# A change to a kernel

A Trainium2 kernel in raw Bass. Each change is traced through the code before it is run; then its result is given, and at the end why.

## The inputs

From the reference program:

~~~python
D_MODEL = 1024
BATCH = 1
SEQ = 128
DEPTH = 2
DEC_BATCH = 1
DEC_SEQ = 512
PAST_LEN = 256
GRID_W = 64
HEAD_DIM = 64
N_Q_HEADS = 8
N_KV_HEADS = 2
GQA_GROUP = N_Q_HEADS // N_KV_HEADS
ATTN_WIDTH = N_Q_HEADS * HEAD_DIM
KV_WIDTH = N_KV_HEADS * HEAD_DIM
CONV_WIDTH = D_MODEL // 2
CONV_K = 3
POOL_WIDTH = D_MODEL // 2
POOL_WINDOWS = (2, 4, 8, 16)
POOL_GROUP = POOL_WIDTH // len(POOL_WINDOWS)
MIX_WIDTH = CONV_WIDTH + ATTN_WIDTH
EVEN_IN = 3 * CONV_WIDTH + ATTN_WIDTH + 2 * KV_WIDTH
ODD_IN = ATTN_WIDTH + 2 * KV_WIDTH + POOL_WIDTH
EVEN_SPLITS = (CONV_WIDTH, 2 * CONV_WIDTH, 3 * CONV_WIDTH, 3 * CONV_WIDTH + ATTN_WIDTH, 3 * CONV_WIDTH + ATTN_WIDTH + KV_WIDTH)
ODD_SPLITS = (ATTN_WIDTH, ATTN_WIDTH + KV_WIDTH, ATTN_WIDTH + 2 * KV_WIDTH)
Q_BLOCK = 128
WINDOW = 128
D_FF = 2816
N_EXPERTS = 8
TOP_K = 2
D_FF_EXPERT = 1024
ROPE_THETA = 10000.0
EPS = 1e-6
N_EVEN = (DEPTH + 1) // 2
N_ODD = DEPTH // 2
kernel_name = 'hybrid_flow_prefix_trunk'
~~~

The reference program's inputs, by name, type and shape:

~~~text
x_prompt: float32 [1, 128, 1024]
x_sample: float32 [1, 512, 1024]
cache_k: float32 [1, 2, 2, 256, 64]
cache_v: float32 [1, 2, 2, 256, 64]
c: float32 [1, 1024]
c_ctx: float32 [1024]
norm1: float32 [2, 1024]
norm2: float32 [2, 1024]
w_mod: float32 [2, 1024, 6144]
b_mod: float32 [2, 6144]
ev_w_in: float32 [1, 1024, 2304]
ev_conv: float32 [1, 3, 512]
ev_q_norm: float32 [1, 64]
ev_k_norm: float32 [1, 64]
ev_w_out: float32 [1, 1024, 1024]
od_w_in: float32 [1, 1024, 1280]
od_q_norm: float32 [1, 64]
od_k_norm: float32 [1, 64]
od_sink: float32 [1, 8]
od_pool_w: float32 [1, 4, 128, 128]
od_pool_scale: float32 [1, 512]
od_w_out: float32 [1, 1024, 1024]
ffn_w1: float32 [1, 1024, 2816]
ffn_w3: float32 [1, 1024, 2816]
ffn_w2: float32 [1, 2816, 1024]
moe_router: float32 [1, 1024, 8]
moe_router_b: float32 [1, 8]
moe_w1: float32 [1, 8, 1024, 1024]
moe_w3: float32 [1, 8, 1024, 1024]
moe_w2: float32 [1, 8, 1024, 1024]
~~~

## The kernel

This version passes the check below. Parts that the changes do not touch are left out, as marked.

~~~python
from contextlib import ExitStack
import concourse.bass as bass
from concourse import mybir
F32 = mybir.dt.float32
F32R = mybir.dt.float32r
I32 = mybir.dt.int32
U32 = mybir.dt.uint32
ALU = mybir.AluOpType
ACT = mybir.ActivationFunctionType
AX = mybir.AxisListType.X
P = 128
D = 1024
KT = D // P
LAT, CTX = 512, 128
TOK = LAT + CTX
TT = TOK // P
HALF = TOK // 2
PAST = 256
HD = 64
SCALE = HD ** -0.5
EPS = 1e-6
NMOD = 6 * D // P
SLAB = 256
NE = 8
MOD_FIRST = 16
SHIFT_PARTS = ((0, 2), (2, 2), (4, 2), (6, 1), (7, 1))
CAP = 192
SLOT_TILES = ((0, P), (P, CAP - P))
SMALL = P
MORE = -(-(TOK - CAP) // SMALL)
ROUNDS = 1 + MORE
NMORE = MORE * NE
MAX_MORE = (2 * TOK - 2 * (CAP - SMALL)) // SMALL
MAX_ITEMS = NE + MAX_MORE
COLS = 2 * MAX_ITEMS
STEPS_OF_RANK = [CAP + SMALL * r for r in range(MORE)] + [P, -1]
NSTEPS = len(STEPS_OF_RANK)
NEXT_COL = P * COLS - 1
FFN_PARTS = (8, 8, 6)
PADW = 8 + LAT + 16 + CTX + 8
CTX0 = 8 + LAT + 16
NEG = -1e30
# ... lines 43 to 49 stand in the diff
S_FFN = 13
S_MOE = 56
T_IN = (0, 134)
T_ATT = (18, 144)
T_OUT = (58, 184)
T_FFN = 66
T_TOK = 192
T_X = T_TOK + TT
T_MOE = T_X + TT
ITEM_TILES = 16 + 2
ITEM_SLABS = 12
T_W13 = T_MOE + 2
M_NORM = (0, 2, 3, 9)
M_V = (1, 8)
M_POOL = 4
M_LOGIT, M_TURN, M_RANK = 10, 11, 12
S_QKV = (6, 2)
O_ROT = (0, 15)
O_ATT = (5, 20)
P_CONV, P_FFN, P_MOE = 0, 4, 26
_KEPT = [("bmod", 2 * NMOD), ("norm1", 2 * KT), ("norm2", 2 * KT), ("conv", 12),
         ("pscale", 4), ("gain", 4), ("sink", 8), ("rbias", NE), ("edge", 64), ("ident", P), ("ones", P)]
_MIXER = [("kc", 2 * PAST), ("vc", 2 * PAST), ("poolw", 4 * P), ("rot", P), ("heads", 2), ("mprev", P),
          ("mnext", P), ("cos", LAT), ("sin", LAT)]
_ROUTE = [("router", KT * NE), ("upper", P), ("desc", NE), ("thr", NMORE), ("cand", NMORE),
          ("lower", NMORE * NMORE), ("jidx", MAX_MORE * NMORE), ("tok", 2 * TT), ("steps", NSTEPS), ("base", NE * NSTEPS),
          ("first", NE), ("ctx", TT), ("large", NE), ("lower8", NE * NE), ("jidx8", NE * NE)]
def offsets(table):
    out, at = {}, 0
    for name, n in table:
        out[name] = (at, n)
        at += n
    return out, at
KEPT, NKEPT = offsets(_KEPT)
# ... lines 84 to 90 stand in the diff
    out = []
    for b in range(4):
        out.append([(0, PAST, None)])
        for o, mask in ((-1, 0), (0, None), (1, 1)):
            if 0 <= b + o < 4:
# ... lines 96 to 102 stand in the diff
        b = t - PAST // P
        if layer == 0 or b < 0:
            out.append((t, 0, 4, {}))
        else:
            masks = {b + o: m for o, m in ((-1, 0), (1, 1)) if 0 <= b + o < 4}
            out.append((t, max(b - 1, 0), min(b + 2, 4), masks))
    return out
def build(nc, xT_d, kept_d, mixer_d, route_d, iota_d, slots0_d, cond_d, condT_d, wsh_d, wmod_d, ws_d, y_d, newk_d, newv_d, rows_d, slots_d, gates_d):
    with ExitStack() as ctx:
        def sb(name, shape, dt=F32, scope=ctx):
            return scope.enter_context(nc.sbuf_tensor(name, shape, dt))
        def sem(name):
            return ctx.enter_context(nc.semaphore(name))
        xT = sb("xT", [P, KT, TOK])
        raw = [sb(f"raw{i}", [P, 8, SLAB]) for i in range(2)]
        w_hi = [sb(f"w_hi{i}", [P, 8, SLAB], F32R) for i in range(2)]
        w_lo = [sb(f"w_lo{i}", [P, 8, SLAB], F32R) for i in range(2)]
        modraw = [sb(f"modraw{i}", [P, D]) for i in range(2)]
        kept = sb("kept", [P, NKEPT])
        modv = sb("modv", [P, 2 * NMOD, 2])
        gainA = sb("gainA", [P, KT, 2])
        scond = sb("scond", [P, 2, D])
        tmpA = sb("tmpA", [P, 2 * PADW])
        tmpB = sb("tmpB", [P, 2 * PADW])
        def kp(name, a=0, n=None):
            at, full = KEPT[name]
            return kept[:, at + a:at + (full if n is None else a + n)]
        def tA(c, n=TOK):
            return tmpA[:, c * PADW:c * PADW + n]
        def tB(c, n=TOK):
            return tmpB[:, c * PADW:c * PADW + n]
        with ExitStack() as r:
            mod_first = [sb("mod_first0", [P, 8, D], F32, r)]
            with ExitStack() as r2:
                mod_first.append(sb("mod_first1", [P, 8, D], F32, r2))
        with ExitStack() as r:
            h_hi = sb("h_hi", [P, KT, TOK], F32R, r)
            h_lo = sb("h_lo", [P, KT, TOK], F32R, r)
        with ExitStack() as r:
            h32 = sb("h32", [P, KT, TOK], F32, r)
            x_rows = sb("x_rows", [P, TT, D], F32, r)
        with ExitStack() as r:
            sb("h_again", [P, 2 * KT * TOK], F32, r)
            with ExitStack() as r2:
                mix_hi = sb("mix_hi", [P, KT, TOK], F32R, r2)
                mix_lo = sb("mix_lo", [P, KT, TOK], F32R, r2)
                q = sb("q", [P, 4, TOK], F32, r2)
                k = sb("k", [P, TOK], F32, r2)
                v = sb("v", [P, TOK], F32, r2)
            with ExitStack() as r2:
                z_sq = sb("z_sq", [P, 2, TOK], F32, r2)
                dump_in = sb("dump_in", [P, D], F32, r2)
                sb("gap0", [P, KT * TOK - 2 * TOK - D], F32, r2)
                z_rot = sb("z_rot", [P, 2, LAT], F32, r2)
                rstd_wide = sb("rstd_wide", [P, TOK], F32, r2)
                sb("gap1", [P, KT * TOK - 2 * LAT - TOK], F32, r2)
# ... lines 159 to 205 left out
        rows, gate_rows, y = six[:, 0:2], six[:, 2:4], six[:, 4:6]
# ... lines 207 to 248 left out
        zsq_ready, sums_done, root_ready, rstd_ready, spread_done, rotated, k_hi_done = (sem(n) for n in (
            "zsq_ready", "sums_done", "root_ready", "rstd_ready", "spread_done", "rotated", "k_hi_done"))
        pooled, pool_hi, pads_zero = sem("pooled"), sem("pool_hi"), sem("pads_zero")
        pool_step, cached_ready, keys_ready, q_hi_done, q_lo_done, max_ready, max_turned, max_in, sink_in = (sem(n) for n in (
            "pool_step", "cached_ready", "keys_ready", "q_hi_done", "q_lo_done", "max_ready", "max_turned", "max_in", "sink_in"))
# ... lines 254 to 265 left out
        copied, silu_done, gated = sem("copied"), sem("silu_done"), sem("gated")
        block = ctx.enter_context(nc.Block())
        def two(a):
            return a.rearrange("p (h n) -> p h n", h=2)
        def banks(pair):
            return pair[:].rearrange("p (h n) -> p h n", h=2)[:, :, 0:HALF]
        pieces = ((0, HALF, 0), (HALF, LAT, 0), (LAT, TOK, 1))
        def at_bank(a, b):
            return slice(a, b) if b <= HALF else slice(512 + a - HALF, 512 + b - HALF)
        def tiles_after(s):
            for s0, t0 in ((S_OUT[1], T_OUT[1]), (S_IN[1], T_IN[1]), (S_FFN, T_FFN), (S_OUT[0], T_OUT[0]), (0, 0)):
                if s >= s0:
                    return t0 + 2 * (s - s0) + 2
        def half(n, it=0, step=0):
            return n // 2 + it * (step // 2)
        def taken(eng, t, it=0, step=0):
            eng.wait_ge(tile_free[t % 2], half(t, it, step) + 1)
        def items(eng):
            eng.wait_ge(routed, 1)
            return eng.value_load(item_no[0:1, MAX_ITEMS:MAX_ITEMS + 1], min_val=NE - 1, max_val=MAX_ITEMS - 1)
        def each_item(eng, last_item, item):
            with eng.Fori(0, last_item) as j:
                item(j, False)
            item(last_item, True)
        def items_by_size(eng, large, small):
            last_item = items(eng)
            n_large = eng.value_load(item_no[0:1, MAX_ITEMS + 1:MAX_ITEMS + 2], min_val=1, max_val=NE)
            with eng.Fori(0, n_large) as j:
                large(j)
            with eng.Fori(n_large, last_item) as j:
                small(j, False)
            small(last_item, True)
            return last_item
        def slabs_done(j, c):
            return j * ITEM_SLABS + (S_MOE + c + 1)
        def gathered_view(part, x):
            return g_hl[:, 4 * x:4 * x + 4, part].rearrange("p (h k) n -> p h k n", h=2)
        def gather_banks(pair):
            return two(pair[:])[:, :, 0:2 * CAP].rearrange("p h (k n) -> p h k n", k=2)
        def hidden_parts(c, m):
            pair, at = pp[m], 512 * (c % 2)
            return pair[:, at:at + CAP], pair[:, at + CAP:at + 2 * CAP]
        def out_bank(m, sl, n):
            return (popr, pm)[n % 2][0:m, 512 * sl:512 * sl + SLAB]
        def turned_bank(i):
            return popr[:, 512 * (i % 2):512 * (i % 2) + SLAB]
        def norm_row(n):
            return (q[:, 0], q[:, 1], k[:], q[:, 2], q[:, 3])[n]
        def norm_tile(l, n):
            return T_IN[l] + 2 * S_QKV[l] + (0, 1, 2, 4, 5)[n]
        def unit_rows(u):
            g = u % 2
# ... lines 318 to 346 stand in the diff
            sp.dma_start(condT[:], condT_d).then_inc(condT_in, 16)
            def load_scale(b):
                sp.dma_start(mod_first[0][:, 2 * b:2 * b + 2], wmod_d[KT + 2 * b:KT + 2 * b + 2].rearrange("t p k -> p t k")
                             ).then_inc(mod_first_in[b], 16)
            def load_shift(b):
                at, n = SHIFT_PARTS[b]
                sp.dma_start(mod_first[1][:, at:at + n], wsh_d[:, at:at + n]).then_inc(sh_in[b], 16)
            def load_x(b):
                sp.dma_start(xT[:, 4 * b:4 * b + 4], xT_d[:, 4 * b:4 * b + 4]).then_inc(x_halves[b], 16)
            load_shift(0)
            sp.dma_start(scond[:], cond_d).then_inc(cond_in, 16)
            load_scale(0)
            load_shift(1)
            load_scale(1)
            load_x(0)
            load_scale(2)
            load_shift(2)
            load_x(1)
            load_scale(3)
            sp.dma_start(raw[0][:], ws_d[0].rearrange("p (k n) -> p k n", k=8)).then_inc(slab_in[0], 16)
            load_shift(3)
            load_shift(4)
            sp.dma_start(raw[1][:], ws_d[1].rearrange("p (k n) -> p k n", k=8)).then_inc(slab_in[1], 16)
            sp.dma_start(mixer[:], mixer_d).then_inc(mixer_in, 16)
            with sp.Fori(1, S_MOE // 2) as i:
                for c in range(2):
                    sp.wait_ge(w_lo_done, i * 2 + (c - 1))
                    sp.dma_start(raw[c][:], ws_d[bass.ds(i * 2 + c, 1)].rearrange("a p (k n) -> (a p) k n", k=8)
                                 ).then_inc(slab_in[c], 16)
            for c in range(2):
                sp.wait_ge(w_lo_done, S_MOE - 1 + c)
                sp.dma_start(raw[c][:], ws_d[S_MOE + c].rearrange("p (k n) -> p k n", k=8)).then_inc(slab_in[c], 16)
            sp.wait_ge(mod_kept, 5)
            sp.dma_start(raw[3][:], ws_d[S_MOE + 3].rearrange("p (k n) -> p k n", k=8)).then_inc(slab_in[3], 16)
            for t in range(TT):
                taken(sp, T_TOK + t)
                sp.dma_start(rows_d[t * P:(t + 1) * P], tok[:, t]).then_inc(rows_out, 16)
            sp.wait_ge(tile_done, T_X)
            sp.dma_start(raw[2][:], ws_d[S_MOE + 2].rearrange("p (k n) -> p k n", k=8)).then_inc(slab_in[2], 16)
            for t in range(TT):
                taken(sp, T_X + t)
                sp.dma_start(y_d[t * P:(t + 1) * P], x_rows[:, t]).then_inc(x_out, 16)
            for sl in range(2):
                sp.dma_start(y_d[TOK + sl * P:TOK + (sl + 1) * P], x_rows[:, sl]).then_inc(x_out, 16)
            sp.wait_ge(meta_out, 16 * 2 * TT)
            sp.dma_start(slots[:], slots_d.rearrange("(p c) n -> p c n", c=COLS)).then_inc(slots_in, 16)
            last_item = items(sp)
            def load(j, c, e):
                sp.wait_ge(w_lo_done, slabs_done(j, c - 4))
                c %= ITEM_SLABS
                sp.dma_start(raw[c % 4][:], ws_d[bass.ds(e * ITEM_SLABS + (S_MOE + c), 1)].rearrange("a p (k n) -> (a p) k n", k=8)
                             ).then_inc(slab_in[c % 4], 16)
            def item(j, last):
                e = sp.value_load(item_no[0:1, bass.ds(j, 1)], min_val=0, max_val=NE - 1)
                for c in range(4, ITEM_SLABS):
                    load(j, c, e)
                if not last:
                    e = sp.value_load(item_no[0:1, bass.ds(j + 1, 1)], min_val=0, max_val=NE - 1)
# ... lines 405 to 410 left out
        def _(pool):
# ... lines 412 to 429 left out
            def load_mods(a, b):
                with pool.Fori(a, b) as i:
                    for c in range(2):
                        pool.wait_ge(mod_used, i * 4 + 2 * (MOD_FIRST + c - 1))
                        pool.dma_start(modraw[c][:], wmod_d[bass.ds(i * 2 + (MOD_FIRST + c), 1)].rearrange("a p k -> (a p) k")
                                       ).then_inc(mod_in[c], 16)
            def attention(l):
# ... lines 437 to 439 left out
                for g in range(2):
                    rows, others = unit_rows(g)
                    kc = mx("kc", l * PAST, PAST)[rows]
                    alone(G.tensor_copy(keysA[g][rows, 0:PAST], kc))
                    alone(G.tensor_copy(keysB[g][0:HD, 0:PAST], kc))
                    alone(G.tensor_tensor(keysA[g][others, 0:PAST], kc, keysA[g][rows, 0:PAST].bitcast(F32), ALU.subtract))
                    alone(G.memset(keysB[g][HD:HD + 1].bitcast(F32), -1.0))
                    alone(G.memset(vals[g][:, :, others], 1.0))
                    alone(G.tensor_copy(vals[g][:, 0:PAST // P, rows],
                                        mx("vc", l * PAST, PAST).rearrange("p (t n) -> p t n", n=P)[:, :, rows]))
                    alone(G.memset(den_row[HD:HD + 1, g, others], 1.0))
                    G.memset(den_row[HD:HD + 1, g, rows], 0.0).then_inc(out_kept, 1)
                    pool.wait_ge(out_kept, (UNITS + 2) * l + g + 1)
# ... lines 453 to 456 left out
                def unit(u, nu, i):
                    n, out = UNITS * l + u + 1, blocks(att_out(u)[unit_rows(u)[0]])
                    pool.wait_ge(out_ready, i * 2 + n)
                    pool.wait_ge(out_kept, i * 2 + ((UNITS + 2) * l + u + 2))
                    G.tensor_copy(unit_mix(mix_hi, u, i), out).then_inc(out_hi_done, 1)
                    pool.wait_ge(out_hi_done, i * 2 + n)
                    G.tensor_tensor(unit_mix(mix_lo, u, i), out, unit_mix(mix_hi, u, i).bitcast(F32), ALU.subtract
                                    ).then_inc(out_kept, 1)
                units(pool, unit)
# ... lines 466 to 490 left out
            def gather(j):
                for sl, (_, n) in enumerate(SLOT_TILES):
                    pool.indirect_dma_start(rows[0:n, sl], None, rows_d, bass.IndirectOffsetOnAxis(ap=from_row[0:n, sl:sl + 1], axis=0)
                                            ).then_inc(rows_in, 16)
            def item(j, last):
# ... lines 496 to 505 left out
                for sl, (_, n) in enumerate(SLOT_TILES):
                    pool.indirect_dma_start(y_d, bass.IndirectOffsetOnAxis(ap=to_row[0:n, sl:sl + 1], axis=0), y[0:n, sl], None,
# ... lines 508 to 514 left out
            for c in range(2):
                for t in range(TT):
                    pool.indirect_dma_start(slots_d, bass.IndirectOffsetOnAxis(ap=slot_no[:, c * TT + t:c * TT + t + 1], axis=0),
# ... lines 518 to 525 left out
        def _(pe):
# ... lines 527 to 537 left out
            def slab(s, t, b_hi, b_lo, n=TOK, kk=KT, it=0, sstep=0, tstep=0, ready=None, order=range(KT), late=None, hook=None):
                if ready is not None:
                    outs = [tile_slot(t + c, it, tstep) for c in range(2)]
                    pe.wait_ge(w_lo_done, s + 1)
                    for n_k, kt in enumerate(order):
                        ready(kt)
                        for c in range(2):
                            w = (slice(None), kt, slice(c * P, c * P + P))
# ... lines 546 to 549 left out
                for c in range(2):
# ... lines 551 to 554 left out
                    for kt in range(kk):
                        if late is not None and c == 0 and kt >= kk - 2:
                            pe.wait_ge(prod_lo, late - kk + kt + 1)
                        w = (slice(None), kt, slice(c * P, c * P + P))
# ... lines 559 to 612 left out
            def rstd_out(n):
                pe.wait_ge(tok_rstd_wide, n + 1)
                for t in range(TT):
                    at = slice(t * P, (t + 1) * P)
                    last = mm(popr[:, at], tB(0)[:, at], ident, start=True, stop=True)
                last.then_inc(tok_rstd_out, 1)
            def project_in(l):
# ... lines 620 to 631 left out
                parts = ({(1, 0): (sums, 0), (1, 1): (spread_out, 0)},
                         {(0, 0): (sums, 1), (0, 1): (spread_out, 1), (1, 0): (sums, 2), (1, 1): (spread_out, 2)},
                         {(1, 0): (sums, 3), (1, 1): (spread_out, 3)})
                for n in range(3):
                    def hook(c, h):
                        if l == 1 and n == 2 and (c, h) == (0, 1):
                            pool_product(3)
                        if (c, h) in parts[n]:
                            do, x = parts[n][c, h]
# ... lines 641 to 644 left out
            def sums(l, n):
                if 5 * l + n:
                    pe.wait_ge(rotated, 5 * l + n)
# ... lines 648 to 652 left out
                mm(po, mx("rot"), norm_row(n)[:, 0:LAT], start=True, stop=True).then_inc(po_done, 1)
            def spread_out(l, n):
                pe.wait_ge(rstd_ready, 5 * l + n + 1)
                pe.wait_ge(po_free, O_ROT[l] + n + 1)
                for t in range(TT):
                    last = mm(po[:, t * P:(t + 1) * P] if t < LAT // P else prow[:, P:2 * P],
                              rstd_wide[:, t * P:(t + 1) * P], ident, start=True, stop=True)
                last.then_inc(spread_done, 1)
            def pool_product(g):
# ... lines 662 to 664 left out
                for a, b, x in pieces:
                    at = a + (8 if x == 0 else CTX0 - LAT)
# ... lines 667 to 677 left out
            def attention(l):
                pe.wait_ge(cached_ready, l + 1)
                pe.wait_ge(keys_ready, 2 * l + 2)
                pe.wait_ge(rotated, 5 * l + 5)
                pe.wait_ge(pm_free, M_V[l] + 1)
                def max_scores(u, b, i):
                    if b == 0:
                        pe.wait_ge(q_hi_done, i * 4 + 2 * (UNITS * l + u + 1))
# ... lines 686 to 693 left out
                def turn_max(u, i):
                    pe.wait_ge(max_ready, i * 2 + (UNITS * l + u + 1))
                    if l or u:
                        pe.wait_ge(max_in, i * 2 + (UNITS * l + u))
# ... lines 698 to 700 left out
                def scores(u, k, i):
                    t, b0, b1, masks = attn_tiles(l, u)[k]
                    x = key_step(l, u, k)
                    at, keys = slice(b0 * P, b1 * P), slice(t * P, (t + 1) * P)
# ... lines 705 to 707 left out
                    if k == 0:
                        pe.wait_ge(q_lo_done, i * 2 + (UNITS * l + u + 1))
                    mm(bank[:, at], keysA[u % 2][:, keys], qA[u % 2][:, at], start=True, stop=False)
                    if k == 0:
                        pe.wait_ge(max_in, i * 2 + (UNITS * l + u + 1))
# ... lines 713 to 716 left out
                def values(u, k, i):
# ... lines 718 to 726 left out
                    at = slice(b0 * P, b1 * P)
                    mm(po[:, at], vals[u % 2][:, t], probs[x % 3][:, at], start=k == 0 and l == 0, stop=k == len(tiles) - 1
                       ).then_inc(values_done, 1)
                def unit(u, nu, i):
                    n = len(attn_tiles(l, u))
                    for k in range(max(n, 5)):
                        if k < n:
                            scores(u, k, i)
                            if k:
                                values(u, k - 1, i)
                        if nu is not None and 1 <= k <= 4:
                            max_scores(nu, k - 1, i)
                    if nu is not None:
                        turn_max(nu, i)
                    values(u, n - 1, i)
# ... lines 742 to 744 left out
                units(pe, unit)
            def project_out(l):
# ... lines 747 to 750 left out
                def attended(kt):
                    if kt == 0:
                        pe.wait_ge(out_kept, (UNITS + 2) * (l + 1))
# ... lines 754 to 806 left out
            def experts():
# ... lines 808 to 813 left out
                def gather(j, x, t):
                    out = tile_slot(t, j, ITEM_TILES)
                    for kt in range(4):
                        at = kt // 2 * 512 + kt % 2 * CAP
                        for sl, (s0, n) in enumerate(SLOT_TILES):
                            last = nc.tensor.transpose(out[:, at + s0:at + s0 + n], rows[0:n, sl, (4 * x + kt) * P:(4 * x + kt + 1) * P],
                                                       ident[0:n, 0:n])
                    last.then_inc(tile_done, 1)
                def gather_small(j, x, t):
                    out = tile_slot(t, j, ITEM_TILES)
                    for kt in range(4):
                        at = kt // 2 * 512 + kt % 2 * CAP
                        last = nc.tensor.transpose(out[:, at:at + SMALL], rows[:, 0, (4 * x + kt) * P:(4 * x + kt + 1) * P], ident)
# ... lines 827 to 872 left out
                def large_item(j):
                    for c in range(8):
                        for m in range(2):
# ... lines 876 to 886 left out
                            for kt in range(KT):
                                a = (slice(None), kt, slice(m * P, m * P + P))
# ... lines 889 to 898 left out
                    for n in range(4):
# ... lines 900 to 903 left out
                        for sl, (s0, m) in enumerate(SLOT_TILES):
                            if n >= 2:
                                pe.wait_ge(y_kept, j * 8 + (2 * n - 3 + sl))
                            for f in range(8):
                                if n == 0 and sl == 0 and f >= 6:
                                    pe.wait_ge(prod_lo, j * 8 + (P_MOE + f + 1))
                                a = (slice(None), f, slice(s0, s0 + m))
# ... lines 911 to 940 left out
        def _(act):
# ... lines 942 to 954 left out
            def norm(n):
# ... lines 956 to 976 left out
                for kt in range(KT):
                    act.wait_ge(scaled, KT * n + kt + 1)
                    for x, (a, b) in enumerate(((0, LAT), (LAT, TOK))):
# ... lines 980 to 984 left out
            def project_in(l):
                s, t = S_IN[l], T_IN[l]
                if l == 1:
                    act.wait_ge(pads_zero, 2)
                    for n in range(2):
                        hi(s + 1)
                        for c in range(2):
# ... lines 992 to 995 left out
                            for a, b, x in pieces:
                                at = a + (8 if x == 0 else CTX0 - LAT)
# ... lines 998 to 1017 left out
                hi(s + 2)
                if l == 1:
                    pool_hi_part(1)
                square_root(l, 1)
                keep_norm_tile(l, 2)
                square_root(l, 2)
                copy_tile(t + 3, v[:])
                hi(s + 3)
                if l == 1:
                    pool_hi_part(2)
                keep_norm_tile(l, 3)
                if l == 1:
                    pool_hi_part(3)
                square_root(l, 3)
                keep_norm_tile(l, 4)
            def keep_norm_tile(l, n):
                t = norm_tile(l, n)
                act.wait_ge(tile_done, t + 1)
                if n >= 2:
                    act.wait_ge(sums_done, 5 * l + n - 1)
                A(two(z_sq[:, n % 2]), banks(pp[t % 2]), ACT.Square, scale=HD ** -0.5).then_inc(zsq_ready, 1)
                A(two(norm_row(n)), banks(pp[t % 2]), ACT.Copy, scale=kp("gain", 2 * l + (n == 2), 1)).then_inc(tile_free[t % 2], 1)
            def square_root(l, n):
                act.wait_ge(sums_done, 5 * l + n + 1)
                A(root[:].rearrange("p t h -> p (t h)"), prow[:, 0:2 * TT], ACT.Sqrt, bias=eps[:]).then_inc(root_ready, 1)
            def pool_hi_part(g):
                act.wait_ge(pm_done, M_POOL + g + 1)
                A(two(mix_hi[:, 4 + g]), banks(pm), ACT.Copy, scale=kp("pscale", g, 1)).then_inc(pool_hi, 1)
            def qk_norm(l):
                act.wait_ge(tile_done, T_ATT[l])
                act.wait_ge(rotated, 5 * l + 3)
                def key_copies(g):
                    rows, _ = unit_rows(g)
                    A(keysA[g][rows, PAST:KEYS], k[rows], ACT.Copy).then_inc(k_hi_done, 1)
                    return A(keysB[g][0:HD, PAST:KEYS], k[rows], ACT.Copy)
                key_copies(0)
                square_root(l, 4)
                key_copies(1).then_inc(keys_ready, 1)
                act.wait_ge(pm_done, M_V[l] + 1)
                for g in range(2):
                    rows, _ = unit_rows(g)
                    last = A(vals[g][:, PAST // P:, rows], pm[:, 0:TOK].rearrange("p (t n) -> p t n", n=P)[:, :, rows], ACT.Copy)
                last.then_inc(pm_free, 1)
                act.dma_start(newk_d[l], k[:, LAT:TOK]).then_inc(kv_out, 16)
                act.dma_start(newv_d[l], v[:, LAT:TOK]).then_inc(kv_out, 16)
            def attention(l):
                def q_hi(u, i):
                    for half_rows in (slice(0, HD), slice(HD, P)):
                        A(blocks(qA[u % 2][half_rows]), unit_q(u, i), ACT.Copy).then_inc(q_hi_done, 1)
                def max_row(u, i):
                    act.wait_ge(max_turned, i * 2 + (UNITS * l + u + 1))
                    row = qB[u % 2][HD:HD + 1]
# ... lines 1070 to 1076 stand in the diff
                                     bias=sinkcur[HD:HD + 1, u % 2, b:b + 1], scale=-SCALE)
                        last.then_inc(sink_in, 1)
                def exps(u, k, i):
                    _, b0, b1, _ = attn_tiles(l, u)[k]
                    x = key_step(l, u, k)
                    act.wait_ge(scores_done, i * 12 + (x + 1))
                    if x >= 3 and k >= 3:
                        act.wait_ge(values_done, i * 12 + (x - 2))
                    A(probs[x % 3][:, b0 * P:b1 * P], pm[:, x % 2 * 512 + b0 * P:x % 2 * 512 + b1 * P], ACT.Exp, scale=SCALE
                      ).then_inc(exp_done, 1)
                def unit(u, nu, i):
                    for k in range(len(attn_tiles(l, u))):
                        exps(u, k, i)
                        if nu is not None and k == 0:
                            q_hi(nu, i)
                    if nu is not None:
                        max_row(nu, i)
                    last = key_step(l, u, len(attn_tiles(l, u)) - 1)
# ... lines 1095 to 1103 stand in the diff
                for n in range(1, 4):
                    if S_OUT[l] + n + 1 < S_MOE:
                        hi(S_OUT[l] + n + 1)
                    squares(2 * l + 1, 2 * n - 2, 2 * n - 1)
            def ffn():
                act.wait_ge(kv_out, 32)
                s, t, p = S_FFN, T_FFN, P_FFN
                for hidden in FFN_PARTS:
                    hi(s + 1)
                    with act.Fori(0, hidden // 2) as i:
                        for c in range(2):
                            act.wait_ge(tile_done, i * 4 + (t + c + 1))
                            A(two(tA(c)), banks(pp[(t + c) % 2]), ACT.Silu).then_inc(tile_free[(t + c) % 2], 1)
                        hi(s + 2, i, 2, 4)
                        for c in range(2):
                            taken(act, t + 2 + c, i, 4)
                            A(fh_hi[:, bass.ds(i * 2 + c, 1)], tB(c).unsqueeze(1), ACT.Copy).then_inc(prod_hi, 1)
                        hi(s + 3, i, 2, 4)
                    s, t, p = s + hidden, t + 2 * hidden, p + hidden
                    for n in range(1, 4):
                        hi(s + n + 1)
                        if hidden == FFN_PARTS[-1]:
                            squares(2, 2 * n - 2, 2 * n - 1)
                    s, t = s + 4, t + 8
            def routing():
                act.wait_ge(pm_done, M_LOGIT + 1)
                A(two(tB(1))[0:NE], banks(pm)[0:NE], ACT.Copy).then_inc(pm_free, 1)
                for t in range(TT):
                    act.wait_ge(tile_done, T_TOK + t + 1)
                    A(tok[:, t], pp[(T_TOK + t) % 2][:, :], ACT.Copy).then_inc(tile_free[(T_TOK + t) % 2], 1)
                act.wait_ge(gap_ready, 1)
                A(rc[:, 4, 0:TT], rc[:, 4, 0:TT], ACT.Exp).then_inc(gap_exp, 1)
                for t in range(TT):
                    act.wait_ge(tile_done, T_X + t + 1)
                    A(x_rows[:, t], pp[(T_X + t) % 2][:, :], ACT.Copy).then_inc(tile_free[(T_X + t) % 2], 1)
            def hi_item(j, c):
                c0 = c % ITEM_SLABS
                before = (28, 28, 0, 0)[c0 % 4]
                act.wait_ge(slab_in[c0 % 4], j * 48 + 16 * (before + c // 4 + 1))
                A(w_hi[c0 % 3][:], raw[c0 % 4][:], ACT.Copy).then_inc(w_hi_done, 1)
            def experts():
                def turned(x, t, j):
                    act.wait_ge(tile_done, j * ITEM_TILES + (t + 1))
                    A(gathered_view(0, x), gather_banks(pp[t % 2]), ACT.Copy).then_inc(g_hi_done, 1)
                def small_item(j, last):
                    def hidden_hi(i):
                        act.wait_ge(e_turned, j * 4 + (i + 1))
                        A(e_hi[:, 2 * i:2 * i + 2, 0:SMALL], turned_bank(i).rearrange("p (m n) -> p m n", m=2), ACT.Copy).then_inc(prod_hi, 2)
                    for i in range(4):
                        t = T_W13 + 4 * i
                        if i:
# ... lines 1155 to 1243 left out
        def _(dve):
# ... lines 1245 to 1260 left out
            def dot(w, n, at, prod=None):
                for x in range(2):
                    if n or x:
                        dve.wait_ge(mod_used, at * 2 + (2 * n + x))
                    V.scalar_tensor_tensor((dump if prod is None else prod)[:], w, 1.0, scond[:, x], ALU.mult, ALU.mult,
                                           accum_out=modv[:, bass.ds(at + n, 1), x:x + 1].rearrange("p a c -> p (a c)")
# ... lines 1267 to 1278 left out
            def norm(n):
# ... lines 1280 to 1298 left out
                def scale(kt):
                    if kt >= 2:
                        dve.wait_ge(h_hi_done if n == 3 else h_ready, KT * n + kt - 1)
                    for x, (a, b) in enumerate(((0, LAT), (LAT, TOK))):
# ... lines 1303 to 1306 left out
                for kt in range(KT):
# ... lines 1308 to 1312 left out
                    for x, (a, b) in enumerate(((0, LAT), (LAT, TOK))):
# ... lines 1314 to 1316 left out
            def conv(n):
# ... lines 1318 to 1329 left out
                for c in range(2):
# ... lines 1331 to 1334 left out
                    for a, b in ((0, LAT), (LAT, TOK)):
# ... lines 1336 to 1343 left out
            def pool_tile(g):
# ... lines 1345 to 1355 left out
                for x0, n in ((8, LAT), (CTX0, CTX)):
# ... lines 1357 to 1385 left out
                pool_tile(1)
                lo(s + 1)
                pool_lo(0)
                rotate(l, 0)
                pool_tile(2)
                lo(s + 2)
                pool_lo(1)
                for n in (1, 2):
                    rotate(l, n)
                pool_tile(3)
                lo(s + 3)
                pool_lo(2)
                pool_lo(3)
                rotate(l, 3)
            def rotate(l, n):
                z, (a, b) = norm_row(n), (z_rot[:, x] for x in range(2))
                dve.wait_ge(root_ready, 5 * l + n + 1)
                step(V.reciprocal(rstd[:], root[:]))
                V.tensor_copy(rstd_wide[:].rearrange("p (x n) -> p x n", n=HD),
                              rstd[:].rearrange("p t h -> p (t h)").unsqueeze(2).to_broadcast([P, 2 * TT, HD])).then_inc(rstd_ready, 1)
                dve.wait_ge(po_done, 5 * l + n + 1)
                V.tensor_tensor(b, po, mx("sin"), ALU.mult).then_inc(po_free, 1)
                step(V.tensor_tensor(a, z[:, 0:LAT], mx("cos"), ALU.mult))
                step(V.tensor_tensor(a, a, b, ALU.add))
                dve.wait_ge(spread_done, 5 * l + n + 1)
                V.tensor_tensor(z[:, 0:LAT], a, po, ALU.mult)
                V.tensor_tensor(z[:, LAT:TOK], z[:, LAT:TOK], prow[:, P:2 * P], ALU.mult).then_inc(rotated, 1)
            def qk_norm(l):
                rotate(l, 4)
                for g in range(2):
                    rows, others = unit_rows(g)
                    dve.wait_ge(k_hi_done, 2 * l + g + 1)
                    last = V.tensor_tensor(keysA[g][others, PAST:KEYS], k[rows], keysA[g][rows, PAST:KEYS].bitcast(F32), ALU.subtract)
                last.then_inc(keys_ready, 1)
            def attention(l):
                dve.wait_ge(rotated, 5 * l + 5)
                def q_lo(u, i):
                    rows, _ = unit_rows(u)
                    dve.wait_ge(q_hi_done, i * 4 + 2 * (UNITS * l + u + 1))
                    V.tensor_tensor(blocks(qB[u % 2][0:HD]), unit_q(u, i), blocks(qA[u % 2][rows]).bitcast(F32), ALU.subtract
                                    ).then_inc(q_lo_done, 1)
                def maxima(u, i):
                    for b in range(4):
                        t = T_ATT[l] + 4 * u + b
                        n = sum(x[1] for x in attn_blocks(l, u)[b])
                        dve.wait_ge(tile_done, i * 8 + (t + 1))
                        V.tensor_reduce(rowmax[:, u % 2, b:b + 1], pp[t % 2][:, 0:n], AX, ALU.max).then_inc(tile_free[t % 2], 1)
                def keep_maxima(u, i):
                    for b in (2, 3):
                        taken(dve, T_ATT[l] + 4 * u + b, i, 8)
                    if l == 0:
# ... lines 1437 to 1443 stand in the diff
                def out(u, i):
                    rows, others = unit_rows(u)
                    dve.wait_ge(po_free, i * 2 + (O_ATT[l] + u + 1))
                    V.reciprocal(spread[rows, 0:512], att_out(u)[others]).then_inc(inverse_done, 1)
                    dve.wait_ge(inverse_done, i * 2 + (UNITS * l + u + 1))
                    V.tensor_tensor(att_out(u)[rows], att_out(u)[rows], spread[rows, 0:512], ALU.mult).then_inc(out_ready, 1)
                def prepare(u, i):
                    q_lo(u, i)
                    maxima(u, i)
# ... lines 1453 to 1463 stand in the diff
            def add_tile(t, d, gate, it=0, tstep=0, dyn=None):
                dve.wait_ge(tile_done, it * tstep + (t + 1))
                for a, b, x in pieces:
                    last = V.scalar_tensor_tensor(xT[:, d, a:b], pp[t % 2][:, at_bank(a, b)], modv[:, gate + d, x:x + 1], xT[:, d, a:b],
                                                  ALU.mult, ALU.add)
                last.then_inc(tile_free[t % 2], 1)
            def project_out(l):
                dve.wait_ge(po_free, O_ATT[l] + UNITS)
                for n in range(4):
                    s = S_OUT[l] + n
                    if s + 1 < S_MOE:
                        lo(s + 1)
                    if l == 0:
                        mods(32 + 2 * n, 2)
                    for c in range(2):
                        add_tile(T_OUT[l] + 2 * n + c, 2 * n + c, NMOD * l + 16)
            def ffn():
                s, t, p, m = S_FFN, T_FFN, P_FFN, 40
                for part, hidden in enumerate(FFN_PARTS):
                    spare = 1 if part == 0 else 2
                    with dve.Fori(0, hidden // 2) as i:
                        lo(s + 1, i, 2)
                        mods(m, spare, i, 2 * spare)
                        lo(s + 2, i, 2)
                        mods(m + spare, spare, i, 2 * spare)
                        for c in range(2):
                            taken(dve, t + c, i, 4)
                            dve.wait_ge(tile_done, i * 4 + (t + 2 + c + 1))
                            V.tensor_tensor(two(tB(c)), banks(pp[(t + c) % 2]), two(tA(c)), ALU.mult).then_inc(tile_free[(t + c) % 2], 1)
                        for c in range(2):
                            dve.wait_ge(prod_hi, i * 2 + (p + c + 1))
                            at = (slice(None), bass.ds(i * 2 + c, 1))
                            V.tensor_tensor(fh_lo[at], tB(c).unsqueeze(1), fh_hi[at].bitcast(F32), ALU.subtract).then_inc(prod_lo, 1)
                    s, t, p, m = s + hidden, t + 2 * hidden, p + hidden, m + spare * hidden
                    if part == 0:
                        keep_mods(40, 8)
                    spare = 1 if part == 2 else 2
                    for n in range(4):
                        lo(s + 1)
                        mods(m, spare)
                        for c in range(2):
                            add_tile(t + c, 2 * n + c, 40)
                        s, t, m = s + 1, t + 2, m + spare
            def lo_item(j, c):
                c0 = c % ITEM_SLABS
                dve.wait_ge(w_hi_done, slabs_done(j, c))
                V.tensor_tensor(w_lo[c0 % 3][:], raw[c0 % 4][:], w_hi[c0 % 3][:].bitcast(F32), ALU.subtract).then_inc(w_lo_done, 1)
            def routing():
                def row(i):
                    return rt[:, i].rearrange("p (t e) -> p t e", e=NE)
                def col(i):
# ... lines 1515 to 1605 left out
            def experts():
                def keep_from(j):
                    V.tensor_copy(from_row[:].unsqueeze(2), slots[:, bass.ds(j * 2, 2), 0:1].bitcast(U32)).then_inc(from_kept, 1)
                def keep_to(j, parts):
                    dve.wait_ge(pool_moved, j * 32 + 16)
                    V.tensor_copy(to_row[:].unsqueeze(2), slots[:, bass.ds(j * 2, 2), 1:2].bitcast(U32))
                    V.tensor_copy(gslot[:].unsqueeze(2), slots[:, bass.ds(j * 2, 2), 2:3])
                    for sl, (_, m) in enumerate(parts):
                        last = V.scalar_tensor_tensor(gate_rows[0:m, sl], modraw[1][0:m],
                                                      slots[0:m, bass.ds(j * 2 + sl, 1), 3:4].rearrange("p a b -> p (a b)"),
                                                      modraw[0][0:m], ALU.mult, ALU.add)
                    last.then_inc(to_kept, 1)
                def keep_out(j, n):
                    for sl, (_, m) in enumerate(SLOT_TILES):
                        dve.wait_ge(out_done, j * 8 + (2 * n + sl + 1))
                        at = slice(n * SLAB, (n + 1) * SLAB)
# ... lines 1622 to 1627 left out
                def small_item(j, last):
                    def hidden_lo(i):
                        dve.wait_ge(prod_hi, j * 8 + (P_MOE + 2 * i + 2))
                        at = (slice(None), slice(2 * i, 2 * i + 2), slice(0, SMALL))
# ... lines 1632 to 1647 left out
                    for n in range(4):
# ... lines 1649 to 1656 left out
                        at = slice(n * SLAB, (n + 1) * SLAB)
# ... lines 1658 to 1663 left out
                def hidden_lo(j, i, parts=(0, 1)):
                    for m in parts:
# ... lines 1666 to 1731 left out
def shape_constants():
# ... lines 1733 to 1744 left out
    rows = np.repeat(np.arange(LAT // 64, dtype=f), 64)
    cols = np.tile(np.arange(64, dtype=f), LAT // 64)
    inv = f(10000.0) ** (-np.arange(HD // 4, dtype=f) / f(HD // 4))
    ang = np.stack([rows[:, None] * inv, cols[:, None] * inv], axis=1)
# ... lines 1749 to 1761 left out
    wide = {
# ... lines 1763 to 1767 left out
        "ctx": np.arange(TT) >= LAT // P, "large": np.where(np.arange(NE) == 0, -1, SMALL),
# ... lines 1769 to 1777 left out
def lay_out(x):
# ... lines 1779 to 1792 left out
    parts = [slabs(w[:, n * SLAB:(n + 1) * SLAB]) for n in range(2) for w in (xa, cg, bg)]
# ... lines 1794 to 1796 left out
    parts += queries_and_keys(ev, 1536)
    eo, oo = x["ev_w_out"][0], x["od_w_out"][0]
    parts.append(slabs(np.concatenate([eo[512 + heads], eo[0:512]])))
    w1, w3, w2 = x["ffn_w1"][0], x["ffn_w3"][0], x["ffn_w2"][0]
    at = 0
    for hidden in FFN_PARTS:
        for n in range(hidden // 2):
            c = slice(at + n * SLAB, at + (n + 1) * SLAB)
            parts += [slabs(w1[:, c]), slabs(w3[:, c])]
        parts.append(slabs(w2[at:at + hidden * P]))
        at += hidden * P
    parts += [slabs(od[:, 768:1280])] + queries_and_keys(od, 0)
    parts.append(slabs(np.concatenate([oo[heads], oo[512:]])))
    for e in range(NE):
        a, b = slabs(x["moe_w1"][0, e]), slabs(x["moe_w3"][0, e])
        parts += [np.stack([a, b], axis=1).reshape(8, P, -1), slabs(x["moe_w2"][0, e])]
    ws = np.concatenate(parts)
# ... lines 1814 to 1822 left out
    def rows(a):
# ... lines 1824 to 1826 left out
    data = {
# ... lines 1828 to 1830 left out
        "sink": rows(x["od_sink"]), "rbias": rows(x["moe_router_b"]), "kc": kc, "vc": vc,
# ... lines 1832 to 1839 left out
def kernel(**inputs):
# ... lines 1841 to 1858 left out
    return (np.ascontiguousarray(y[None, LAT:]), np.ascontiguousarray(y[None, :LAT]),
            np.ascontiguousarray(new_k), np.ascontiguousarray(new_v))
~~~

## The check

Each version is built for the chip and then run in the instruction-level simulator with its race detector on. The run must end, and the outputs must be finite and agree with the reference within bounds. A version can fail by a data race, a semaphore race, a deadlock, NaN or inf, wrong values, a read of memory that it has not written, or a refusal by the build. The simulator fills memory that was never written with NaN and refuses most reads of bytes that still belong to an earlier tile.

## Change 1, to the kernel above

~~~diff
--- before.py
+++ after.py
@@ -43,7 +43,7 @@
 KEYS = PAST + TOK
 KEY_TILES = KEYS // P
 UNITS = 10
-CTX_UNITS = 8
+CTX_UNITS = 2
 STEPS = 8 * 6 + 2
 S_IN = (0, 47)
 S_OUT = (9, 52)
@@ -84,7 +84,7 @@
 MIXER, NMIXER = offsets(_MIXER)
 ROUTE, NROUTE = offsets(_ROUTE)
 def attn_blocks(layer, u):
-    if u >= CTX_UNITS:
+    if u < CTX_UNITS:
         return [[(PAST + LAT, CTX, None)]] * 4
     if layer == 0:
         return [[(0, 512, None), (512, 256, None)]] * 4
@@ -96,7 +96,7 @@
                 out[b].append((PAST + (b + o) * P, P, mask))
     return out
 def attn_tiles(layer, u):
-    if u >= CTX_UNITS:
+    if u < CTX_UNITS:
         return [((PAST + LAT) // P, 0, 4, {})]
     out = []
     for t in range((PAST + LAT) // P):
@@ -318,29 +318,31 @@
             return slice(g * HD, g * HD + HD), slice((1 - g) * HD, (1 - g) * HD + HD)
         def unit_q(u, i):
             rows, _ = unit_rows(u)
-            if u >= CTX_UNITS:
+            if u < CTX_UNITS:
                 return q[rows, :, LAT:TOK]
-            return q[rows, bass.ds(i + u // 2, 1), 0:LAT].rearrange("p a (b n) -> p (a b) n", b=4)
+            return q[rows, bass.ds(i + (u - CTX_UNITS) // 2, 1), 0:LAT].rearrange("p a (b n) -> p (a b) n", b=4)
         def unit_mix(buf, u, i):
             rows, _ = unit_rows(u)
-            if u >= CTX_UNITS:
+            if u < CTX_UNITS:
                 return buf[rows, 0:4, LAT:TOK]
-            return buf[rows, bass.ds(i + u // 2, 1), 0:LAT].rearrange("p a (b n) -> p (a b) n", b=4)
+            return buf[rows, bass.ds(i + (u - CTX_UNITS) // 2, 1), 0:LAT].rearrange("p a (b n) -> p (a b) n", b=4)
         def blocks(a):
             return a.rearrange("p (b n) -> p b n", b=4)
         def att_out(u):
             return tB(u % 2, 512)
         def units(eng, unit):
+            for u in range(CTX_UNITS):
+                unit(u, u + 1, 0)
             with eng.Fori(0, 3) as i:
-                unit(0, 1, i)
-                unit(1, 2, i)
-            for u in range(6, UNITS):
+                for u in range(CTX_UNITS, CTX_UNITS + 2):
+                    unit(u, u + 1, i)
+            for u in range(CTX_UNITS + 6, UNITS):
                 unit(u, u + 1 if u + 1 < UNITS else None, 0)
         def head(u, i):
             g = u % 2
-            return slice(4 * g, 4 * g + 4) if u >= CTX_UNITS else bass.ds(i + (4 * g + u // 2), 1)
+            return slice(4 * g, 4 * g + 4) if u < CTX_UNITS else bass.ds(i + (4 * g + (u - CTX_UNITS) // 2), 1)
         def key_step(l, u, k=0):
-            return STEPS * l + (6 * u + k if u <= CTX_UNITS else 6 * CTX_UNITS + u - CTX_UNITS + k)
+            return STEPS * l + (u + k if u < CTX_UNITS else CTX_UNITS + 6 * (u - CTX_UNITS) + k)
         @block.sync
         def _(sp):
             sp.dma_start(kept[:], kept_d).then_inc(kept_in, 16)
@@ -1070,7 +1072,7 @@
                     A(row, prow[0:1, :], ACT.Copy).then_inc(max_in, 1)
                     if l == 1:
                         act.wait_ge(max_in, i * 2 + (UNITS * l + u + 1))
-                        parts = 4 if u >= CTX_UNITS else 1
+                        parts = 4 if u < CTX_UNITS else 1
                         for b in range(parts):
                             at = slice(b * 512 // parts, (b + 1) * 512 // parts)
                             last = A(tA(u % 2, 512)[HD:HD + 1, at], row[:, at].bitcast(F32), ACT.Exp,
@@ -1095,9 +1097,9 @@
                     act.wait_ge(values_done, i * 12 + (last + 1))
                     act.wait_ge(out_kept, i * 2 + ((UNITS + 2) * l + u + 1))
                     A(att_out(u), po, ACT.Copy).then_inc(po_free, 1)
+                act.wait_ge(rotated, 5 * l + 5)
                 q_hi(0, 0)
                 max_row(0, 0)
-                act.wait_ge(rotated, 5 * l + 5)
                 units(act, unit)
             def project_out(l):
                 hi(S_OUT[l] + 1)
@@ -1437,7 +1439,7 @@
                         V.tensor_copy(rowmax_r[:, u % 2], rowmax[:, u % 2]).then_inc(max_ready, 1)
                         return
                     own, scaled_own = (a[:, head(u, i)] for a in (kp("sink"), sink8))
-                    if u < CTX_UNITS:
+                    if u >= CTX_UNITS:
                         own, scaled_own = own.to_broadcast([P, 4]), scaled_own.to_broadcast([P, 4])
                     V.tensor_copy(sinkcur[:, u % 2], own)
                     V.tensor_tensor(rowmax_r[:, u % 2], rowmax[:, u % 2], scaled_own, ALU.max).then_inc(max_ready, 1)
@@ -1453,11 +1455,14 @@
                     keep_maxima(u, i)
                 for u in range(3):
                     prepare(u, 0)
+                for u in range(CTX_UNITS):
+                    out(u, 0)
+                    prepare(u + 3, 0)
                 with dve.Fori(0, 2) as i:
-                    for u in range(2):
+                    for u in range(CTX_UNITS, CTX_UNITS + 2):
                         out(u, i)
                         prepare(u + 3, i)
-                for u in range(4, UNITS):
+                for u in range(CTX_UNITS + 4, UNITS):
                     out(u, 0)
                     if u + 3 < UNITS:
                         prepare(u + 3, 0)
~~~

### Trace

1. Hunks in order.
   - `CTX_UNITS` goes from 8 to 2. The context units become u = 0, 1 and the latent units 2..9. `attn_blocks` and `attn_tiles` flip their test.
   - `unit_q`, `unit_mix` and `head` flip the test and index by `(u - CTX_UNITS) // 2`. They touch `q`, `mix_hi`, `mix_lo`, `sink` and `sink8`.
   - `units` runs units 0, 1, then three trips over u = 2, 3, then 8, 9. `key_step` is renumbered, which feeds `probs`, the halves of `pm`, `scores_done`, `exp_done` and `values_done`.
   - On ACT, `parts` flips and the wait on `rotated` moves ahead of `q_hi(0, 0)`.
   - On DVE, the broadcast test flips, and outs 0 and 1 with prepares 3 and 4 are peeled before the loop.

2. Unit coverage. Trips i = 0, 1, 2 run units 2,3 / 4,5 / 6,7, and then 8 and 9 follow. The `q` index for u=2 is i+0. For nu=4 at i=2 it is i+1 = 3, which is unit 8, and (8-2)//2 = 3. Unit 9 gives 7//2 = 3. Parity u%2 still selects the KV group. Every latent pair is visited once and the context pair once.

3. DVE order. Prepares 0, 1, 2 come first, then out0/prep3 and out1/prep4. Loop i=0 gives out2/prep5 and out3/prep6; i=1 gives out4/prep7 and out5/prep8. The tail is out6/prep9, then outs 7, 8, 9. `head` for prepare(6, 1) is 1+4g+2 = 4g+3, which is right for unit 8. `tile_done` is `i * 8 + (t + 1)`: two units of four tiles per trip. `half` adds i·4 for step 8, two tiles per `pp` buffer per unit. The counts agree.

4. Step numbers. Units 0 and 1 have x = 0, 1; unit 2 has 2..7; unit 9 has 44..49. The total is 50 = `STEPS` (8·6+2). In layer 0, `attn_tiles` gives a latent unit t = 0..5, six tiles; in layer 1 also six. Two units make 12, matching `i * 12`, and 12 is a multiple of both 2 and 3, so `x % 2` and `x % 3` hold in the loop.

5. Does a `probs` buffer get overwritten while PE reads it? `exps` waits on `values_done` only when `x >= 3 and k >= 3`. Unit 2, k=0 has x=2; k=1 has x=3 and takes `probs[0]`, last read by unit 0. ACT ended unit 0 with `act.wait_ge(values_done, i * 12 + (last + 1))`, value 1, and unit 1 with value 2. Thus all earlier units are finished. At k=3, x=5 waits for 3, that is step 2, the previous user of `probs[2]`. At k=5, x=7 waits for 5, covering step 4. The question is settled by those two waits.

6. Halves of `pm`: scores use a half by x%2, and the line with the wait is left out. Consecutive x values still alternate halves, and PE enters attention only after `pm_free` reaches `M_V[l] + 1`. Nothing printed ties that bank choice to the position of the context units.

7. Does `q_hi(0, 0)` read unrotated queries? It now reads `q[rows, :, LAT:TOK]`, all four rows, and `norm_row` 3 and 4 are `q[:, 2]` and `q[:, 3]`. `rotate(l, 4)` makes `rotated` 5l+5, and the moved `act.wait_ge(rotated, 5 * l + 5)` precedes the read. DVE and PE take the same wait. Can this hang? ACT has already issued `square_root(l, 4)` in `qk_norm`, the root that `rotate(l, 4)` needs; the other inputs come from PE before its attention. There is no cycle.

8. Start of the pipeline, by hand for l=0. PE scores unit 0 at k=0, and ACT's `exps(0,0)` follows, then `q_hi(1)`. PE runs `max_scores(1, 0..3)` at k = 1..4, since the range is max(1, 5). DVE `prepare(1)` raises `max_ready` to 2, `turn_max(1)` follows, and ACT's `max_row(1)` clears. `values(0,0)` is issued after `turn_max`. ACT then needs `out_kept` 1, met by the Pool preamble's two increments. Unit 1 needs 2, also preamble. In unit 1, `q_hi(2)` and `max_scores(2)` feed `prepare(2)`, so DVE reaches out(0), which needs `po_free` `O_ATT[0]+1` = 6, given by unit 0's copy. Unit 2's copy needs `out_kept` 3, Pool's unit 0. Every wait has an earlier supplier.

9. Reuse of `qA` and `qB`. `q_hi(2)` overwrites `qA[0]` after ACT saw `values_done` 1, so unit 0's scores have completed, as matmuls complete in program order according to the Trainium skill's TensorE page. `q_lo(2)` waits on `q_hi_done`, hence after that point too. `q_hi(3)` in unit 2 follows `values_done` 2.

10. `sinkcur` in layer 1. Context unit 0 takes `sink[:, 0:4]` and unit 1 `sink[:, 4:8]`, each [P, 4], without broadcast; latent units broadcast one column. `max_row` splits into four 128-column exps for u < 2, with one `sink_in` increment on the last. Is `sinkcur[:, 0]` overwritten by `prepare(2)` while those four exps read it? `prepare(2)` needs tiles from `max_scores(2)`, which PE issues after `scores(1,0)`, gated by `max_in` of unit 1; ACT, a strict FIFO by the skill's ScalarE rows, raises that after unit 0's exps. For later units, prepare(u+3) follows `po_free` of u, raised after `max_row(u+1)`.

11. Overlay of `mix_hi` and `mix_lo`. The Pool's first write now lands in rows 0:4, columns 512:640, in elements 512..639, 1152..1279, 1792..1919 and 2432..2559. `z_sq` ends at 1280 and `dump_in` covers 1280..2303, so the first write now meets `dump_in`, and in `mix_lo` it meets `z_rot` (0..1023) and `rstd_wide` (1024..1663). Does anything still use them? `z_rot` and `dump_in` belong to DVE work before attention; the printed DVE attention calls no `mods`. Pool waits for `out_ready`, raised by DVE after `rotate(l, 4)`. PE reads of `rstd_wide` end before `spread_done`, which DVE waited for; reads of `z_sq` precede `sums_done`, then root and rotate. The chain covers all four.

12. Context keys, values and PSUM. Keys columns 768:896 come from `key_copies` (PAST:896), with the low part via `keys_ready`; `vals` tile 6 comes from the copy behind `pm_free`. PE waits for both. In layer 0, `start` at k=0 spans blocks 0..4 for the context tile as for latent tile 0, so no stale `po` columns are added. Layer 1's opening matmul is left out; its operands are chosen by u%2 in the printed parts. `project_out` waits for `out_kept` (UNITS+2)(l+1) = 12 or 24: two preamble plus ten units per layer.

13. Weighing. The riskiest new access is `q_hi(0, 0)` reading all four query rows, closed by the moved `rotated` wait; next is Pool's early context write over `dump_in` and `rstd_wide`, closed by `out_ready`. Counts, parity and indices agree on first, middle and last trips. The remaining doubt is a left-out line in `max_scores`, `scores` or `values` that assumes context units last. The forecast is a pass.

Verdict before the run: it passes the check (chance of passing: 88 in 100).

### Result

The version passed the check. It also gave the right result on a Trainium2 chip.

## Why change 1 passed

A near version failed with a data race:

~~~text
RaceCondition: Single-core race (core 0)
READ(q) without proper synchronization with prior op WRITE(q) which is Activation instruction #63, but this READ is only synchronized with Activation instructions through #62.
Prior Instruction I-7113 : ACT Activation out=[dt.float32@q_set+1920:[[2560, 128], [1, 640]]] in=[dt.float32@pp1_set:[[1024, 128], [512, 2], [1, 320]], 0, dt.float32@kept_set+144:[[484, 128], [1, 1]], 0] func=ActivationFunctionType.Copy  update:S[tile_free1]++1
Current Instruction I-7127 : ACT Activation out=[dt.float32r@qA0_set:[[512, 64], [1, 512]]] in=[dt.float32@q_set+512:[[2560, 64], [640, 4], [1, 128]], 0, 1, 0] func=ActivationFunctionType.Copy  update:S[q_hi_done]++1
~~~

From that version to this one:

~~~diff
--- before.py
+++ after.py
@@ -1098,7 +1098,7 @@
                     act.wait_ge(out_kept, i * 2 + ((UNITS + 2) * l + u + 1))
                     A(att_out(u), po, ACT.Copy).then_inc(po_free, 1)
+                act.wait_ge(rotated, 5 * l + 5)
                 q_hi(0, 0)
                 max_row(0, 0)
-                act.wait_ge(rotated, 5 * l + 5)
                 units(act, unit)
             def project_out(l):
~~~

The easiest break is ACT's first `q_hi(0, 0)`. Unit 0 used to be a latent unit and read only `q[rows, 0]`, whose rotation `act.wait_ge(rotated, 5 * l + 3)` in `qk_norm` already covers. As a context unit it reads `q[rows, :, LAT:TOK]`, so it also takes `q[:, 2]` and `q[:, 3]`, the rows of norms 3 and 4.

The near version placed `act.wait_ge(rotated, 5 * l + 5)` after that read. Its message pairs I-7113, the `Copy` of 640 elements into `q_set+1920`, with I-7127, which reads four strips of 128 from `q_set+512`. 1920 is 3·640: the fourth row, written by `keep_norm_tile(l, 4)`. Both are ACT instructions, and the read was synchronized only through Activation #62, not #63. By the message, program order between two such ACT instructions does not count.

With the wait first, `rotated` 5l+5 comes from `rotate(l, 4)`, which needs `root_ready` 5l+5, raised by ACT after that copy. The wait also puts the read behind DVE's scaling of columns 512 to 639. Values without that scaling would be a second effect; not run. No cycle arises: `square_root(l, 4)` is issued earlier, in `qk_norm`. The rule comes from the message; the ordering comes from the code.

The trace in hindsight. The forecast was right. Step 7 decided it: it named the four-row read and the moved `rotated` wait, and step 13 ranked that access first. It described the danger as reading unrotated queries; the pair in the message is ACT's own copy into `q[:, 3]`, which the same wait covers. Step 6 rested on a left-out line for the `pm` halves, as did the layer 1 opening matmul in step 12 and the doubt in step 13; the simulator pass and the correct chip result settle these for this version.

To carry over. When units are reordered so that the first one reads a wider slice, check that the wait before that first read covers every producer of the slice, earlier writes by the same engine included.
